# A change to a kernel

A Trainium2 kernel in raw Bass. Each change is traced through the code before it is run; then its result is given, and at the end why.

## The inputs

From the reference program:

~~~python
D_MODEL = 2048
BATCH = 1
SEQ = 256
DEPTH = 1
HEAD_DIM = 64
Q_BLOCK = 128
A_GROUPS = ((128, 1), (512, 4), (2048, 16))
A_HEADS_PER_GROUP = 4
A_HEADS = A_HEADS_PER_GROUP * len(A_GROUPS)
B_HEADS = 8
B_KV_HEADS = 2
B_WINDOW = 128
C_HEADS = 12
C_KV_HEADS = 2
CMP_BLOCK = 32
CMP_STRIDE = 16
CMP_HIDDEN = 256
SLC_BLOCK = 64
SLC_TOPK = 16
C_WINDOW = 512
N_BRANCHES = 3
D_FF = 5632
RMS_EPS = 1e-6
NEG_INF = -1e30
A_OUT = A_HEADS_PER_GROUP * HEAD_DIM
B_OUT = B_HEADS * HEAD_DIM
C_OUT = C_HEADS * HEAD_DIM
A_QKV_COLS = 3 * A_HEADS * HEAD_DIM
B_Q_COLS = B_HEADS * HEAD_DIM
B_KV_COLS = 2 * B_KV_HEADS * HEAD_DIM
C_Q_COLS = C_HEADS * HEAD_DIM
C_KV_COLS = 6 * C_KV_HEADS * HEAD_DIM
C_GATE_COLS = 3 * C_HEADS
GATE_COLS = N_BRANCHES * D_MODEL
IN_COLS = A_QKV_COLS + B_Q_COLS + B_KV_COLS + C_Q_COLS + C_KV_COLS + C_GATE_COLS + GATE_COLS
DEPTH_2 = 2
GRID_W = 64
D_MIX = D_MODEL
N_MIXERS = 4
D_GROUP = D_MIX // N_MIXERS
N_NA_HEADS = D_GROUP // HEAD_DIM
def setup_inputs(seed=0):
    out = dict(first_inputs(seed))
    for name, value in second_inputs(seed + 1).items():
        if name != "x":
            out[name + "_2"] = value
    return out
def setup_inputs(seed=0):
    import zlib
    import numpy as np
    out = dict(_drawn_inputs(seed))
    spreads = {}
    factors = {'qk_gain': 3.149,
     'sinks': 8.0,
     'cmp_pos': 8.0,
     'ffn2_norm': 2.83,
     'norm_g_2': 8.0,
     'b_ada_2': 7.006,
     'na_rel_bias_2': 8.0,
     'conv_b_2': 8.0,
     'conv_ln_g_2': 8.0,
     'conv_ln_b_2': 8.0,
     'final_g_2': 5.523}
    for name, (base, spread) in spreads.items():
        noise = np.random.default_rng([zlib.crc32(name.encode()), seed]).standard_normal(out[name].shape)
        drawn = base * np.exp(spread * noise) if base else spread * noise
        out[name] = __import__('jax').numpy.asarray(drawn.astype(out[name].dtype))
    for name, factor in factors.items():
        out[name] = (out[name] * factor).astype(out[name].dtype)
    return out
~~~

## The kernel

This version passes the check below. Parts that the changes do not touch are left out, as marked.

~~~python
from contextlib import ExitStack
from math import prod
import numpy as np
import concourse.bass as bass
from concourse import mybir
F32 = mybir.dt.float32
F32R = mybir.dt.float32r
ALU = mybir.AluOpType
ACT = mybir.ActivationFunctionType
AXX = mybir.AxisListType.X
P = 128
S = 256
TT = S // P
D = 2048
DC = D // P
FF = 5632
FC = FF // P
DH = 64
EPS = 1e-6
W2 = 2 * P
KC = 4
SLAB = KC * W2
RING = 4
SPLIT_FFN, SPLIT_MIX = 4, 3
WN, WK = 512, 2
DOWN = FC // WK
NCMP, CMP_STRIDE, CMP_END = 15, 16, 31
TAPS = 31
SHIFT = 16
SQUARE = 32
GU_GROUPS, DOWN_GROUPS = FF // WN, D // WN
GU_SLABS = 16 * GU_GROUPS
FFN_SLABS, FFN_GROUPS = GU_SLABS + DOWN * DOWN_GROUPS, GU_GROUPS + DOWN_GROUPS
PROJ, GATES, BRANCH, OUTG = 18, 24, 24, D // WN
BR_SLABS = 4 + 8 + 16
MIX_SLABS = 4 * PROJ + 1 + 8 + 4 * GATES + BR_SLABS + 8 * OUTG
MIX_GROUPS = PROJ + 1 + GATES + BRANCH + OUTG
PIECE = 26
LAY_SLABS, LAY_GROUPS = 4 * PIECE + 4 + 8 * OUTG, PIECE + 4 + OUTG
S_F1, S_MIX = 0, FFN_SLABS
S_F2 = S_MIX + MIX_SLABS
S_LAY = [S_F2 + FFN_SLABS, S_F2 + FFN_SLABS + LAY_SLABS]
S_END = S_LAY[1] + LAY_SLABS
G_F1, G_MIX = 0, FFN_GROUPS
G_F2 = G_MIX + MIX_GROUPS
G_LAY = [G_F2 + FFN_GROUPS, G_F2 + FFN_GROUPS + LAY_GROUPS]
# ... lines 47 to 50 left out
    for first, groups, ups in ((G_F1, FFN_GROUPS, GU_GROUPS), (G_MIX, MIX_GROUPS, 0), (G_F2, FFN_GROUPS, GU_GROUPS),
                               (G_LAY[0], LAY_GROUPS, 0), (G_LAY[1], LAY_GROUPS, 0)):
        start = 1 - pairs[-1] if pairs else 0
        pairs += [1 - start] * ups + [(start + i) % 2 for i in range(groups - ups)]
    return pairs
PAIR = bank_pairs()
# ... lines 57 to 62 stand in the diff
    late = ADA_LOADS - ADA_EARLY
    return early + [GU_SLABS + 9 + m * (DOWN * DOWN_GROUPS - 24) // late for m in range(late)]
ADA_AT = ada_places()
# ... lines 66 to 69 left out
S_CG = proj_at(PROJ)
S_GATES = S_CG + 1
CGW = DH
# ... lines 73 to 122 left out
    half = DH // 2
# ... lines 124 to 155 left out
AT = 2 * SLAB
SILU = AT + 2 * FC * S
ADA_RING = SILU + 2 * WN
# ... lines 159 to 162 left out
CRAW, CBLK, CHID = GT + 4096, GT + 4608, GT + 5568
# ... lines 164 to 188 left out
LATE_AT = SILU
UN = max(DIST + MIX_END - BASE_END, ADA_ACC + 2 * WN)
LNX = LPT
YRS = LPT + 512
# ... lines 193 to 198 stand in the diff
assert RES + TT * D <= LSQ
assert LATE_AT + CONST_COLS - MIX_END <= UN
RAW_GROUPS = 2
XW = S + 2
# ... lines 203 to 211 left out
    def mark(self, *key):
        key = key[0] if len(key) == 1 else key
        self.n += 1
        self.marks[key] = self.n
        return self.handle, 1
    def after(self, *key):
        key = key[0] if len(key) == 1 else key
        return self.handle, self.marks[key] if self.final else 1
def build(nc, a, out, const, marks, final):
    ctx = ExitStack()
    with ctx:
# ... lines 223 to 226 left out
        def sem(name):
            return ctx.enter_context(nc.semaphore(name))
# ... lines 229 to 232 left out
        hx = sbr("h_split", [P, 2, DC, S])
        kcs = sb("kcs", [P, 3, NCMP])
        stage = sb("stage", [P, RING, SLAB])
# ... lines 236 to 243 left out
        rstd = sb("rstd", [P, 6, TT])
# ... lines 245 to 260 left out
        def over(name, shape, dtype, at):
            return nc.alloc_sbuf_tensor_at(name, shape, dtype, offset=arena_at + 4 * at)
        ws = over("split_slabs", [P, SPLIT_FFN, 2, SLAB], F32R, 0)
        narrow_ws = over("narrow_split_slabs", [P, SPLIT_MIX, 2, SLAB], F32R, SHIFT)
        u_at = SHIFT + 3 * 2 * SLAB
        U = over("U", [P, UN], F32, u_at)
# ... lines 267 to 272 stand in the diff
        raw_last = over("raw_split_last", [P, XW], F32R, u_at + SILU)
        shift_out = sb("shift_out", [P, 2])
        norm_split = over("norm_split", [P, 2, 2, 2 * S], F32R, u_at + LEB)
        osp = over("heads_split", [P, 12, 2, S], F32R, u_at + OSP)
        msp = over("merged_split", [P, 2, DC, S], F32R, u_at + MSP)
        ps = ctx.enter_context(nc.psum_tensor("ps", [P, 8, 512], F32))
        def u(start, *shape):
            v = U[0:shape[0], start:start + prod(shape[1:])]
            if len(shape) == 3:
                v = v.rearrange("p (a b) -> p a b", a=shape[1])
            if len(shape) == 4:
                v = v.rearrange("p (a b c) -> p a b c", a=shape[1], b=shape[2])
            return v
        def cst(name, rows=P):
# ... lines 287 to 322 left out
        ident_in, const_in, gain_in, par_in, mix_in, late_in, small_in, final_in, out_done = (sem(n) for n in (
            "ident_in", "const_in", "gain_in", "par_in", "mix_in", "late_in", "small_in", "final_in", "out_done"))
        bias_sp, bias_pool, partner_in = sem("bias_sp"), sem("bias_pool"), sem("partner_in")
        gate_row_in, gate_in = sem("gate_row_in"), sem("gate_in")
        gate_row = nc.dram_tensor("gate_row", (2, D), F32, kind="Internal").ap()
        x_in = [sem(f"x_in{b}") for b in range(4)]
        x_first = sem("x_first")
        slab_in = [sem(f"slab_in{k}") for k in range(RING)]
        ada_in = [sem(f"ada_in{k}") for k in range(2)]
        slab_done = sem("slab_done")
        evacuated = sem("evacuated")
        silu_done = sem("silu_done")
# ... lines 335 to 340 stand in the diff
        joined = signal("raw_parts_joined")
        token_half, x_half, gained = (signal(n) for n in ("token_half", "x_half", "h_gained"))
        h_ready, turned, squared, mean_done, root_done, rstd_ready, scaled, rounded = (signal(n) for n in (
            "h_ready", "x_turned", "squared", "mean_done", "root_done", "rstd_ready", "scaled", "rounded"))
# ... lines 345 to 349 left out
        vec_out = signal("vector_results")
# ... lines 351 to 354 left out
        def rows(w, chunk0, n):
            return w.rearrange("(c p) n -> p c n", p=P)[:, chunk0:chunk0 + n, :]
        plain = set()
# ... lines 358 to 369 left out
        def paired_heads(w, col, per, j0):
            for k in range(DC // KC):
                n = len(slabs)
                view = stage_view(n, KC, W2)
                src = rows(w, k * KC, KC)[:, :, col:col + 2 * per * DH].rearrange("p c (g j d) -> p c g j d", g=2, j=per)
# ... lines 375 to 388 left out
        def stream():
# ... lines 390 to 410 left out
            for w, per, kc_ in ((a["w_branch_b"][0], 4, 4), (a["w_branch_c"][0], 6, 3)):
                src = w.rearrange("(g j d) n -> g d j n", g=2, j=per)
# ... lines 413 to 434 left out
        for n, parts in enumerate(slabs):
            _count[n % RING] += 16 * len(parts)
            loaded.append(_count[n % RING])
        out_slabs = {n for l in range(2) for n in range(S_LAY[l] + LAY_SLABS - 8 * OUTG, S_LAY[l] + LAY_SLABS)}
        in_wide_ring = lambda n: n < S_MIX or S_F2 <= n < S_LAY[0] or n in out_slabs
        stage_starts = (S_F1, S_F2 - 8 * OUTG, S_F2, S_LAY[0] + LAY_SLABS - 8 * OUTG, S_END - 8 * OUTG)
        by_vector = {n for n in wide if (n + (n > S_CG)) % 2 and n - max(s for s in stage_starts if s <= n) >= 4}
# ... lines 442 to 447 stand in the diff
        last_branch = S_F2 - 8 * OUTG - 1
        for n in range(len(slabs)):
            if n in (S_F1, S_MIX, S_F2, S_LAY[0], min(out_slabs), S_LAY[1] + LAY_SLABS - 8 * OUTG):
# ... lines 451 to 466 left out
            if n == S_F2 + 3:
                before[n] = max(before[n], last_branch)
            _user[slot[n]] = _last = n
            _k += 1
        def slab_loaded(n):
            return slab_in[n % RING], loaded[n]
# ... lines 473 to 479 stand in the diff
            return sum(prod(dst.shape[1:]) * dst.shape[0] for dst, _ in slabs[n]) // P
        def acc(g):
            return ps[:, 2 * PAIR[g], :]
        def acc2(g):
            return ps[:, 2 * PAIR[g]:2 * PAIR[g] + 2, :]
        def gate_acc(f):
            return 1 - PAIR[(G_F1, G_F2)[f]]
# ... lines 487 to 596 left out
        def _(sp):
# ... lines 598 to 655 left out
            for l in range(2):
                for n in range(S_LAY[l], S_LAY[l] + LAY_SLABS):
# ... lines 658 to 671 left out
                    if l == 1 and n == S_LAY[l] + 4 * PIECE + 16:
                        sp.wait_ge(*h_ready.after("cat", 1, 2))
# ... lines 674 to 683 left out
        @block.gpsimd
        def _(pool):
            def rest(n):
# ... lines 687 to 692 stand in the diff
                if (l, b) == (0, 3):
                    m1 = DC - 1
                    nc.gpsimd.tensor_tensor(plain_h[:, m1, :], raw_part(l, 0, m1)[:, 0:S].bitcast(F32), raw_part(l, 1, m1)[:, 0:S].bitcast(F32), ALU.add
                                            ).then_inc(*joined.mark(l, "last"))
                lo_at = raw_views[l][2]
                parts = [raw_views[l][0][:, at + m0 * XW:at + m1 * XW].rearrange("p (c w) -> p c w", c=m1 - m0)[:, :, 0:S].bitcast(F32) for at in (0, lo_at)]
                nc.gpsimd.tensor_tensor(plain_h[:, m0:m1, :], parts[0], parts[1], ALU.add).then_inc(*joined.mark(l, b))
            for n in range(S_END):
                for l in range(2):
                    if n == S_LAY[l] + 2:
                        pool.wait_ge(slab_done, S_LAY[l])
# ... lines 704 to 706 left out
                if n == S_MIX + 8:
                    pool.wait_ge(slab_done, S_MIX)
# ... lines 709 to 711 left out
                        pool.dma_start(w2[:, kv], a["cmp_w2"][0, kv].rearrange("(c p) n -> p c n", p=P)).then_inc(mix_in, 16)
                if n == S_LAY[0] + MASKED:
                    pool.wait_ge(slab_done, S_LAY[0])
# ... lines 715 to 721 stand in the diff
                        pool.wait_ge(*gained.after(3 + l, 3, 1))
                        if l == 1:
                            pool.wait_ge(*h_ready.after("cat", 0, 2))
# ... lines 725 to 730 left out
                        for k in range(4):
                            nc.gpsimd.tensor_tensor(nbias[:, 2 * k:2 * k + 2], bias_windows(k), mask, ALU.add).then_inc(*pool_out.mark(l, k))
        @block.tensor
        def _(pe):
            mm = nc.tensor.matmul
            def transpose(dst, src):
                n = src.shape[0]
                return nc.tensor.transpose(dst, src, ident[0:n, 0:n])
# ... lines 739 to 742 left out
            def split_passes(bank, n, moving, first, last, chunks=KC, width=W2, col0=0, outs=2):
# ... lines 744 to 752 left out
                for c in range(outs):
                    for kk in range(chunks):
                        at = col0 + c * P
                        ins = mm(bank[:, c * S:(c + 1) * S], w[1][:, kk, at:at + P], moving(kk, 0),
                                 start=False, stop=last and c == outs - 1 and kk == chunks - 1)
                return ins
            def value_passes(bank, n, k):
# ... lines 760 to 767 left out
                for T in range(TT):
                    for kk in range(KC):
                        ins = mm(bank[:, T * W2:(T + 1) * W2], hx[:, 0, KC * k + kk, T * P:(T + 1) * P], w[1][:, kk, :],
# ... lines 771 to 790 left out
            def head_gates(g, n):
# ... lines 792 to 798 left out
                for kk in range(DC):
                    ins = mm(acc(g)[0:CGW, 0:S], w[1][:, kk, :], hx[:, 0, kk, :], start=False, stop=kk == DC - 1)
# ... lines 801 to 833 left out
            def first_product(g, n, r):
                def passes(k, which, i, first=False, last=False):
                    w = slab_part(n + k, which).rearrange("p (c w) -> p c w", c=KC)
                    for c in range(2):
                        for kk in range(KC):
                            ins = mm(acc(g)[:, c * S:(c + 1) * S], w[:, kk, c * P:(c + 1) * P], hx[:, i, KC * k + kk, :],
                                     start=first and c == 0 and kk == 0, stop=last and c == 1 and kk == KC - 1)
                    return ins
                def high(k):
# ... lines 843 to 845 left out
                    pe.wait_ge(*slab_split(n + k))
                    passes(k, 1, 0)
                def low(k):
                    pe.wait_ge(*h_ready.after(r, k))
                    passes(k, 0, 1, last=k == 3).then_inc(slab_done, 1)
# ... lines 851 to 856 left out
            def wide_passes(pair, n, stationary, first, last):
                w = [slab_part(n, i).rearrange("p (c w) -> p c w", c=WK) for i in range(2)]
                pe.wait_ge(hi_done, nth[n])
# ... lines 860 to 864 left out
                pe.wait_ge(*slab_split(n))
                for kk in range(WK):
                    for T in range(TT):
# ... lines 868 to 873 stand in the diff
                    for kk in range(WK):
                        for T in range(TT):
                            ins = mm(ps[:, 2 * pair + T, :], hx[:, k, kk, T * P:(T + 1) * P], w[i][:, kk, :],
                                     start=first and kk == 0, stop=False)
                    return ins
                pe.wait_ge(hi_done, nth[n])
# ... lines 880 to 882 left out
                pe.wait_ge(*h_ready.after(0, 0, "first"))
                sweep(0, 1)
                pe.wait_ge(*slab_split(n))
                sweep(1, 0).then_inc(slab_done, 1)
            def last_passes(pair, n, stationary, r):
                w = [slab_part(n, i).rearrange("p (c w) -> p c w", c=WK) for i in range(2)]
                pe.wait_ge(hi_done, nth[n])
                for T in range(TT):
# ... lines 891 to 895 left out
                    for kk in range(WK):
                        ins = mm(ps[:, 2 * pair + T, :], stationary(kk, 0)[:, T * P:(T + 1) * P], w[1][:, kk, :],
                                 start=False, stop=kk == WK - 1)
                    ins.then_inc(*(token_half.mark(r) if T == 0 else (slab_done, 1)))
            def tail_passes(pair, n, stationary, r):
                for T in range(TT):
                    for k in range(TAIL):
# ... lines 903 to 910 left out
                        for kk in range(WK):
                            ins = mm(ps[:, 2 * pair + T, :], stationary(k, kk, 0)[:, T * P:(T + 1) * P], w[1][:, kk, :],
# ... lines 913 to 937 left out
            def ffn(f, s0, g0, r):
                def between(i):
                    if i == ADA_AT[-1] + ADA_FOLD:
                        ada_fold(f)
                for j in range(GU_GROUPS):
                    for side in range(2):
                        if side == 0 and j > 0:
                            pe.wait_ge(silu_done, GU_GROUPS * f + j)
                        elif g0 + j > 0:
                            pe.wait_ge(evacuated, g0 + j if side else g0 - 1)
                        for q in range(8):
                            n = s0 + 16 * j + 8 * side + q
                            if (f, j, side, q) == (0, 0, 0, 0):
                                opening_passes(gate_acc(f), n)
# ... lines 952 to 957 stand in the diff
                            if (f, j, side, q) == (0, 0, 1, 5):
                                turn_late_params()
                            if (f, j, side, q) == (1, 0, 0, 1):
                                turn_x(2, 3)
                            between(n - s0)
                s1, g1 = s0 + GU_SLABS, g0 + GU_GROUPS
# ... lines 964 to 976 stand in the diff
                        else:
                            wide_passes(PAIR[g1 + d], n, act_, q == 0, q == DOWN - 1)
                        between(n - s0)
# ... lines 980 to 1318 left out
        def _(act):
            fn = nc.scalar.activation
            def chained(ins, *key):
                ins.then_inc(*act_out.mark(*key))
                act.wait_ge(*act_out.after(*key))
# ... lines 1324 to 1331 left out
            cursor = [0]
            def rounded_part(n):
                return fn(slab_part(n, 0, size(n)), stage[:, n % RING, 0:size(n)], ACT.Copy)
# ... lines 1335 to 1341 stand in the diff
                        rounded_part(m).then_inc(hi_done, 1)
                    cursor[0] += 1
            square_n = [0]
            def squares(r, b, tokens=range(TT)):
# ... lines 1346 to 1358 left out
            def rstd_of(r):
                act.wait_ge(*mean_done.after(r))
                fn(root[:, r % 2, :], meansq[:, r % 2, :], ACT.Sqrt, bias=eps, scale=1.0 / D).then_inc(*root_done.mark(r))
# ... lines 1362 to 1375 left out
            def shift_h(r, b, shift):
                act.wait_ge(*scaled.after(r, b))
                act.wait_ge(slab_done, S_LAY[r - 3] + 4 * RAW_GROUPS - 4 + b + 1)
                for c in range(4):
                    m = 4 * b + c
                    last = fn(hx[:, 0, m, :], plain_h[:, m, :], ACT.Identity, bias=shift[:, m:m + 1])
                    if c % 2:
                        last.then_inc(*gained.mark(r, b, c // 2))
            def silu(f, j, s0, r):
# ... lines 1385 to 1398 stand in the diff
                act.wait_ge(*act_out.after("labs"))
                fn(lgt[:, 1, :], lgt[:, 0, :], ACT.Exp, scale=-1.0).then_inc(*act_out.mark("lexp"))
                act.wait_ge(*vec_out.after("par", 2))
                fn(cact[:, :], pcol("c_2", 0, DC), ACT.Silu).then_inc(*act_out.mark("cact"))
            def ffn_act(f, s0, g0, r):
# ... lines 1404 to 1411 stand in the diff
                            squares(2, 3)
                        if (f, j, q) == (1, 0, 7):
                            rstd_of(2)
                        if (f, j, q) == (0, 0, 8):
# ... lines 1416 to 1429 stand in the diff
                        if f == 0:
                            round_h(1, i // DOWN - 1, pcol("mix_norm", 0, DC))
                        else:
                            round_raw(0, i // DOWN - 1)
# ... lines 1434 to 1660 left out
        def _(dve):
            v = nc.vector
            def chained(ins, *key):
                ins.then_inc(*vec_out.mark(*key))
                dve.wait_ge(*vec_out.after(*key))
# ... lines 1666 to 1671 left out
                chained(v.tensor_scalar(half, meansq[:, r % 2, :], -0.5 / D, -0.5 * EPS, ALU.mult, ALU.add), "half", r)
# ... lines 1673 to 1682 left out
                chained(v.tensor_scalar(half, mean_T, -0.5 / D, -0.5 * EPS, ALU.mult, ALU.add), "half", 5, T)
# ... lines 1684 to 1702 left out
            def turn_block(r, b, a, ks=range(P // SQUARE)):
# ... lines 1704 to 1708 left out
                for k in ks:
                    part = slice(k * SQUARE, (k + 1) * SQUARE)
# ... lines 1711 to 1713 left out
            def shift_columns(l, ranges):
                for m0, m1 in ranges:
# ... lines 1716 to 1722 left out
                    src = mod[:, l, m0:m1].unsqueeze(2).broadcast_to([P, n, XW - S])
# ... lines 1724 to 1733 left out
            def scale_h(l, b):
# ... lines 1735 to 1737 left out
                part, spread = plain_h[:, 4 * b:4 * b + 4, :], ps[:, 5, 0:S].unsqueeze(1).broadcast_to([P, 4, S])
# ... lines 1739 to 1776 left out
            def slab_lo(n):
                if n in by_vector:
                    dve.wait_ge(hi_done, nth[n])
                    v.tensor_tensor(slab_part(n, 1), stage[:, n % RING, :], slab_part(n, 0).bitcast(F32), ALU.subtract).then_inc(lo_vec, 1)
            def ada(f, m):
                b, k = m // 8, m % 8
# ... lines 1783 to 1789 stand in the diff
                    dve.wait_ge(ada_load, ADA_LOADS * f + m)
                    ins = v.scalar_tensor_tensor(total, w[:, 0, :], cact[:, 2 * k:2 * k + 1], total, ALU.mult, ALU.add)
                ins.then_inc(ada_step, 1)
                dve.wait_ge(ada_step, ADA_LOADS * f + m + 1)
                sums = ada_total if k == 7 else total
                v.scalar_tensor_tensor(sums, w[:, 1, :], cact[:, 2 * k + 1:2 * k + 2], total, ALU.mult, ALU.add).then_inc(ada_load, 1)
                if k == 7:
                    dve.wait_ge(ada_load, ADA_LOADS * f + m + 1)
                    v.transpose(total, ada_total).then_inc(ada_turned, 1)
                    dve.wait_ge(ada_turned, ADA_GROUPS * f + b + 1)
                    v.reduce_sum(ada_sums[:, 16 * b:16 * b + 16], total.rearrange("p (i r) -> p i r", r=SQUARE), AXX).then_inc(ada_summed, 1)
# ... lines 1801 to 1807 left out
            def ffn_vec(f, s0, g0, r):
                def gated(j):
                    at = GU_GROUPS * f + j
                    dve.wait_ge(slab_done, s0 + 16 * j + 16)
                    dve.wait_ge(silu_done, at + 1)
                    sil = u(SILU, P, TT, WN)
# ... lines 1814 to 1839 stand in the diff
                            ada(f, m)
                def residual(d):
                    xs, sums = x[:, :, d * WN:(d + 1) * WN], acc2(g0 + GU_GROUPS + d)
                    if d < DOWN_GROUPS - 1:
                        dve.wait_ge(slab_done, s0 + GU_SLABS + DOWN * (d + 1))
                        v.scalar_tensor_tensor(xs, sums, 0.5, xs, ALU.mult, ALU.add).then_inc(evacuated, 1)
                    else:
                        dve.wait_ge(*token_half.after(r + 1))
                        v.scalar_tensor_tensor(xs[:, 0], sums[:, 0], 0.5, xs[:, 0], ALU.mult, ALU.add).then_inc(*x_half.mark(r + 1))
                        dve.wait_ge(slab_done, s0 + GU_SLABS + DOWN * (d + 1))
                        v.scalar_tensor_tensor(xs[:, 1], sums[:, 1], 0.5, xs[:, 1], ALU.mult, ALU.add).then_inc(evacuated, 1)
                for j in range(GU_GROUPS):
                    for q in range(16):
# ... lines 1853 to 1862 stand in the diff
                            rstd_of(r)
                        if (f, j, q) == (0, 0, 13):
                            late_params()
                        if (f, j, q) == (0, 1, 1):
                            dve.wait_ge(*act_out.after("cact"))
                        if f == 0 and 2 <= j < 7 and q == 1:
                            log_sigmoid(j - 2)
                for i in range(DOWN * DOWN_GROUPS):
# ... lines 1871 to 1880 stand in the diff
                        shift_columns(0, ((0, DC - 1), (DC - 1, DC)))
                    if i >= DOWN and 4 <= i % DOWN < 8:
                        turn_block(r + 1, i // DOWN - 1, i % DOWN - 4)
                    if i >= DOWN and i % DOWN == 11:
# ... lines 1885 to 1890 left out
            def modulation(f):
                dve.wait_ge(ada_folded, f + 1)
                folded = ps[:, 4, 0:16 * ADA_GROUPS].rearrange("p (c a) -> p c a", a=P // SQUARE)
                for a in range(P // SQUARE):
                    part = slice(a * SQUARE, (a + 1) * SQUARE)
# ... lines 1896 to 2010 left out
            def scale_rows(un):
                E, T = un["E"], un["T"]
# ... lines 2013 to 2421 left out
~~~

## The check

Each version is built for the chip and then run in the instruction-level simulator with its race detector on. The run must end, and the outputs must be finite and agree with the reference within bounds. A version can fail by a data race, a semaphore race, a deadlock, NaN or inf, wrong values, a read of memory that it has not written, or a refusal by the build. The simulator fills memory that was never written with NaN and refuses most reads of bytes that still belong to an earlier tile.

## Change 1, to the kernel above

~~~diff
--- before.py
+++ after.py
@@ -57,6 +57,11 @@
 ADA_GROUPS, ADA_LOADS = 12, 96
 ADA_FOLD = 4
 ADA_EARLY = 64
+STR_SLABS, STR_GROUPS = (3, 5, 7), range(1, 9)
+STR_COLS = WN // 2
+BY_VECTOR = (10, 15)
+TURN_ACT = {4: (0, 0), 6: (0, 1), 8: (1, 0), 9: (1, 1)}
+ROUND_ACT, REST_ACT = (8, 11), (8, 12)
 def ada_places():
     free = [i for i in range(25, GU_SLABS) if i % 16 not in range(3, 9)]
     early = [free[m * len(free) // ADA_EARLY] for m in range(ADA_EARLY)]
@@ -193,6 +198,11 @@
 TAIL = 3
 FINAL_PARTS = ((0, 0, 1024), (0, 1024, 2048), (1, 0, 512), (1, 512, 1024), (1, 1024, 1536), (1, 1536, 2048))
 LGT = 8192
+HELD = 4 * STR_GROUPS[-1] * S
+PLAIN_RING = AT - SHIFT + HELD
+COMB = AT - SHIFT + FC * S + HELD
+JOIN = PLAIN_RING
+assert 2 * 2 * 3 * STR_COLS <= FC * S - HELD and 2 * 4 * len(STR_SLABS) * P <= FC * S - HELD
 MSP = GT + 16 * S
 GATE_B, FINAL_B, DIAG, RES = 0, 8192, CT, CY
 assert YRS + S <= LATE_AT and FINAL_B + D <= CT and DIAG + 2 * WN <= UPAD
@@ -267,6 +277,8 @@
         ats = over("act_split", [P, 2, FC * S], F32R, u_at + AT - SHIFT)
         blocks_r = sbr("blocks_split", [P, P])
         squares_split = over("squares_split", [P, 2, 2, 2 * S], F32R, u_at + SQ_SPLIT)
+        comb = over("combined_split", [P, 2, 4, len(STR_SLABS) * P], F32R, u_at + COMB)
+        pws = over("plain_split", [P, 2, 2, 3 * STR_COLS], F32R, u_at + PLAIN_RING)
         raw_views = [(nc.alloc_sbuf_tensor_at("raw_split_0", [P, DC * S + DC * XW], F32R, offset=hx_at),
                       nc.alloc_sbuf_tensor_at("raw_plain_0", [P, DC * S + DC * XW], F32, offset=hx_at), DC * S),
                      (over("raw_split_1", [P, 2 * DC * XW], F32R, u_at + RAW), over("raw_plain_1", [P, 2 * DC * XW], F32, u_at + RAW), DC * XW)]
@@ -335,6 +347,8 @@
         hi_done, lo_pool, lo_vec = sem("hi_done"), sem("lo_pool"), sem("lo_vec")
         act_hi, act_lo = sem("act_hi"), sem("act_lo")
         act_turned = sem("act_turned")
+        slab_summed, plain_hi, plain_lo = sem("slab_summed"), sem("plain_hi"), sem("plain_lo")
+        gate_copied, gate_summed, comb_hi, comb_ready = sem("gate_copied"), sem("gate_summed"), sem("comb_hi"), sem("comb_ready")
         ada_step, ada_load = sem("ada_step"), sem("ada_load")
         ada_turned, ada_summed, ada_folded = sem("ada_turned"), sem("ada_summed"), sem("ada_folded")
         block_turned = signal("block_turned")
@@ -442,6 +456,10 @@
         by_vector |= {n for l in range(2) for n in range(S_LAY[l], S_LAY[l] + 4 * PIECE) if n - S_LAY[l] not in RAW_BY_POOL}
         by_vector |= {S_F2 + 1, S_F2 + 3}
         by_vector -= {s + 16 * j + 5 for s in (S_F1, S_F2) for j in range(1, GU_GROUPS + 1)}
+        summed = [s + 16 * j + q for s in (S_F1, S_F2) for j in STR_GROUPS for q in STR_SLABS]
+        nth_sum = {n: k + 1 for k, n in enumerate(summed)}
+        by_vector -= {s + 16 * j + q for s in (S_F1, S_F2) for j in STR_GROUPS for q in range(16) if q not in BY_VECTOR}
+        by_vector |= set(summed)
         by_vector |= {proj_at(p) + 2 for p in range(1, PROJ)} | {S_GATES + 4 * p + 2 for p in range(GATES)}
         by_vector |= {S_LAY[l] + LAY_SLABS - 8 * OUTG + k for l in range(2) for k in (0, 1, 3)}
         nth, nth_pool, nth_vec, slot, before, _user, _k = {}, {}, {}, {}, {}, {}, 0
@@ -473,7 +491,16 @@
         def slab_split(n):
             return (lo_vec, nth_vec[n]) if n in by_vector else (lo_pool, nth_pool[n])
         def released(n):
+            if n in nth_sum:
+                return plain_lo, nth_sum[n]
             return (slab_done, n + 1) if n in plain else slab_split(n)
+        def plain_part(n, which):
+            return pws[:, nth_sum[n] % 2, which, :]
+        def sums_of(n):
+            up = PAIR[G_F1 if n < S_MIX else G_F2]
+            return ps[:, 2 * up:2 * up + 2, :].rearrange("p b w -> p (b w)")
+        def col_blocks(v):
+            return v.rearrange("p (b w) -> p b w", w=STR_COLS)
         def slab_part(n, which, width=SLAB):
             return (ws if in_wide_ring(n) else narrow_ws)[:, slot[n], which, 0:width]
         def size(n):
@@ -687,6 +714,11 @@
                 pool.wait_ge(hi_done, nth[n])
                 nc.gpsimd.tensor_tensor(slab_part(n, 1, size(n)), stage[:, n % RING, 0:size(n)],
                                         slab_part(n, 0, size(n)).bitcast(F32), ALU.subtract).then_inc(lo_pool, 1)
+            def rest_plain(n):
+                pool.wait_ge(plain_hi, nth_sum[n])
+                pool.wait_ge(slab_summed, nth_sum[n])
+                nc.gpsimd.tensor_tensor(plain_part(n, 1), stage[:, n % RING, STR_COLS:SLAB],
+                                        plain_part(n, 0).bitcast(F32), ALU.subtract).then_inc(plain_lo, 1)
             def join_raw(l, b):
                 pool.wait_ge(*h_ready.after("raw", l, b))
                 m0, m1 = 4 * b, 4 * b + 4
@@ -715,7 +747,9 @@
                     pool.wait_ge(ada_folded, 2)
                     pool.dma_start(U[:, LATE_AT:LATE_AT + CONST_COLS - MIX_END], const[:, MIX_END:CONST_COLS]
                                    ).then_inc(late_in, 16)
-                if n not in plain and n not in by_vector:
+                if n in nth_sum:
+                    rest_plain(n)
+                elif n not in plain and n not in by_vector:
                     rest(n)
                 for l in range(2):
                     if n == S_LAY[l] + MASKED:
@@ -868,6 +902,33 @@
                         ins = mm(ps[:, 2 * pair + T, :], stationary(kk, 0)[:, T * P:(T + 1) * P], w[1][:, kk, :],
                                  start=False, stop=last and kk == WK - 1)
                 ins.then_inc(slab_done, 1)
+            def summed_passes(pair, n, q, first, last):
+                m = STR_SLABS.index(q)
+                whole = [col_blocks(plain_part(n, i)) for i in range(2)]
+                sums = [col_blocks(slab_part(n, i)) for i in range(2)]
+                def tokens(kk, T):
+                    return lambda i: hx[:, i, WK * q + kk, T * P:(T + 1) * P]
+                def combined(s):
+                    return lambda i: comb[:, i, s, m * P:(m + 1) * P]
+                low, high = slice(0, STR_COLS), slice(STR_COLS, WN)
+                of_plain = ((tokens(0, 0), ps[:, 4, low]), (combined(3), ps[:, 2 * pair, low]), (tokens(1, 0), ps[:, 2 * pair, high]))
+                of_sums = ((combined(0), ps[:, 5, low]), (combined(1), ps[:, 5, high]), (combined(2), ps[:, 4, high]),
+                           (tokens(1, 1), ps[:, 2 * pair + 1, high]))
+                pe.wait_ge(plain_hi, nth_sum[n])
+                for k, (stationary, sums_to) in enumerate(of_plain):
+                    for i in range(2):
+                        mm(sums_to, stationary(i), whole[0][:, k, :], start=first and k == 0 and i == 0, stop=False)
+                pe.wait_ge(hi_done, nth[n])
+                for k, (stationary, sums_to) in enumerate(of_sums):
+                    for i in range(2):
+                        mm(sums_to, stationary(i), sums[0][:, k, :], start=first and k == 0 and i == 0, stop=False)
+                pe.wait_ge(plain_lo, nth_sum[n])
+                for k, (stationary, sums_to) in enumerate(of_plain):
+                    mm(sums_to, stationary(0), whole[1][:, k, :], start=False, stop=last and k == 2)
+                pe.wait_ge(*slab_split(n))
+                for k, (stationary, sums_to) in enumerate(of_sums):
+                    ins = mm(sums_to, stationary(0), sums[1][:, k, :], start=False, stop=last and k > 0)
+                ins.then_inc(slab_done, 1)
             def opening_passes(pair, n):
                 w = [slab_part(n, i).rearrange("p (c w) -> p c w", c=WK) for i in range(2)]
                 def sweep(i, k, first=False):
@@ -952,6 +1013,12 @@
                                 continue
                             if j == 0 and side == 0 and (q % 2 == 0 or (f, q) == (0, 1)):
                                 pe.wait_ge(*h_ready.after(r, q // 2))
+                            if n in nth_sum:
+                                if (j, q) == (STR_GROUPS[0], STR_SLABS[0]):
+                                    pe.wait_ge(comb_ready, f + 1)
+                                summed_passes(gate_acc(f), n, q, q == STR_SLABS[0], q == 7)
+                                between(n - s0)
+                                continue
                             wide_passes(PAIR[g0] if side else gate_acc(f), n, lambda kk, i, q=q: hx[:, i, WK * q + kk, :], q == 0, q == 7)
                             if (f, j, side) == (0, 0, 0) and q in (1, 2):
                                 turn_first(1 + q)
@@ -964,13 +1031,13 @@
                 for d in range(DOWN_GROUPS):
                     if d == 0:
                         pe.wait_ge(silu_done, GU_GROUPS * (f + 1))
-                        pe.wait_ge(act_lo, GU_GROUPS * (f + 1) - 1)
+                        pe.wait_ge(act_lo, 2 * (GU_GROUPS * (f + 1) - 1))
                     else:
                         pe.wait_ge(evacuated, g1 + d - 1)
                     for q in range(DOWN):
                         n = s1 + DOWN * d + q
                         if d == 0 and q == DOWN - 2:
-                            pe.wait_ge(act_lo, GU_GROUPS * (f + 1))
+                            pe.wait_ge(act_lo, 2 * GU_GROUPS * (f + 1))
                         act_ = lambda kk, i, q=q: ats[:, i, (WK * q + kk) * S:(WK * q + kk + 1) * S]
                         if (d, q) == (DOWN_GROUPS - 1, DOWN - 1):
                             last_passes(PAIR[g1 + d], n, act_, r + 1)
@@ -1335,7 +1402,16 @@
             def round_upto(n):
                 while cursor[0] <= min(n, len(slabs) - 1):
                     m = cursor[0]
-                    if m not in plain:
+                    if m in nth_sum:
+                        k = nth_sum[m]
+                        act.wait_ge(*slab_loaded(m))
+                        if k > 2:
+                            act.wait_ge(slab_done, summed[k - 3] + 1)
+                        fn(plain_part(m, 0), stage[:, m % RING, STR_COLS:SLAB], ACT.Copy).then_inc(plain_hi, 1)
+                        act.wait_ge(slab_done, before[m] + 1)
+                        act.wait_ge(slab_summed, k)
+                        fn(slab_part(m, 0), sums_of(m), ACT.Copy).then_inc(hi_done, 1)
+                    elif m not in plain:
                         act.wait_ge(*slab_loaded(m))
                         if before[m] is not None:
                             act.wait_ge(slab_done, before[m] + 1)
@@ -1385,14 +1461,27 @@
                 act.wait_ge(slab_done, s0 + 16 * j + 8)
                 act.wait_ge(*rstd_ready.after(r))
                 if f + j > 0:
-                    act.wait_ge(act_turned, GU_GROUPS * f + j)
+                    act.wait_ge(act_turned, 2 * (GU_GROUPS * f + j))
                 for T in range(TT):
                     last = fn(u(SILU, P, TT, WN)[:, T, :], ps[:, 2 * gate_acc(f) + T, :], ACT.Silu, scale=rstd[:, r, T:T + 1])
                 last.then_inc(silu_done, 1)
-            def round_act(f, j):
-                act.wait_ge(act_turned, GU_GROUPS * f + j + 1)
-                for k in range(2):
-                    fn(ats[:, 0, (4 * j + 2 * k) * S:(4 * j + 2 * k + 2) * S], ps[:, 6 + k, :], ACT.Copy).then_inc(act_hi, 1)
+            def copy_gate(f, j, s0):
+                act.wait_ge(slab_done, s0 + 16 * j + 8)
+                act.wait_ge(act_turned, 2 * (GU_GROUPS * f + j))
+                fn(u(SILU + STR_COLS, P, STR_COLS), ps[:, 4, 0:STR_COLS], ACT.Copy).then_inc(gate_copied, 1)
+            def silu_summed(f, j, r):
+                act.wait_ge(gate_summed, len(STR_GROUPS) * f + j - STR_GROUPS[0] + 1)
+                for T in range(TT):
+                    half = u(SILU, P, TT, WN)[:, T, :]
+                    last = fn(half, half, ACT.Silu, scale=rstd[:, r, T:T + 1])
+                last.then_inc(silu_done, 1)
+            def round_combined(f):
+                act.wait_ge(*vec_out.after("combined", f))
+                fn(comb[:, 0, :, :].rearrange("p s m -> p (s m)"), u(COMB + 4 * len(STR_SLABS) * P, P, 4 * len(STR_SLABS) * P), ACT.Copy
+                   ).then_inc(comb_hi, 1)
+            def round_act(f, j, k):
+                act.wait_ge(act_turned, 2 * (GU_GROUPS * f + j) + k + 1)
+                fn(ats[:, 0, (4 * j + 2 * k) * S:(4 * j + 2 * k + 2) * S], ps[:, 7, :], ACT.Copy).then_inc(act_hi, 1)
             def late_params():
                 act.wait_ge(small_in, SMALL)
                 fn(lgt[:, 0, :], logit[:, :, :].rearrange("p a b -> p (a b)"), ACT.Abs).then_inc(*act_out.mark("labs"))
@@ -1404,8 +1493,8 @@
                 for j in range(GU_GROUPS):
                     for q in range(16):
                         round_upto(s0 + 16 * j + q)
-                        if j > 0 and q == 10:
-                            round_act(f, j - 1)
+                        if j > 0 and q in ROUND_ACT:
+                            round_act(f, j - 1, ROUND_ACT.index(q))
                         if (f, j) == (0, 0) and q in (5, 6):
                             squares(0, q - 3)
                         if (f, j, q) == (1, 0, 5):
@@ -1416,14 +1505,20 @@
                             act.wait_ge(const_in, 16)
                             fn(blocks_r[:, :], blocks, ACT.Copy).then_inc(*act_out.mark("blocks"))
                             rstd_of(0)
-                        if q == 11:
+                        if j not in STR_GROUPS and q == 11:
                             silu(f, j, s0, r)
+                        if j == 0 and q == 12:
+                            round_combined(f)
+                        if j in STR_GROUPS and q == 11:
+                            copy_gate(f, j, s0)
+                        if j in STR_GROUPS and q == 14:
+                            silu_summed(f, j, r)
                         if (f, j, q) == (0, 0, 15):
                             late_params()
                 for i in range(DOWN * DOWN_GROUPS):
                     round_upto(s0 + GU_SLABS + i)
-                    if i == 10:
-                        round_act(f, GU_GROUPS - 1)
+                    if i in ROUND_ACT:
+                        round_act(f, GU_GROUPS - 1, ROUND_ACT.index(i))
                     if i >= DOWN and i % DOWN == 6:
                         squares(r + 1, i // DOWN - 1)
                     if i >= DOWN and i % DOWN == 10:
@@ -1783,7 +1878,7 @@
                 dve.wait_ge(ada_in[m % 2], 16 * ((ADA_LOADS * f + m) // 2 + 1))
                 if k == 0 and ADA_GROUPS * f + b >= 1:
                     dve.wait_ge(ada_summed, ADA_GROUPS * f + b)
-                w, total = u(ADA_RING, P, 2, WK, WN)[:, m % 2], ps[:, 5, :]
+                w, total = u(ADA_RING, P, 2, WK, WN)[:, m % 2], ps[:, 6, :]
                 if k == 0:
                     ins = v.tensor_scalar(total, w[:, 0, :], cact[:, 0:1], None, ALU.mult)
                 else:
@@ -1814,26 +1909,77 @@
                     for T in range(TT):
                         last = v.scalar_tensor_tensor(sil[:, T, :], acc2(g0)[:, T, :], rstd[:, r, T:T + 1], sil[:, T, :], ALU.mult, ALU.mult)
                     last.then_inc(evacuated, 1)
-                def turn_act(j, a):
-                    rows = slice(a * SQUARE, (a + 1) * SQUARE)
-                    src = u(SILU, P, TT, WN).rearrange("p t (c w) -> p t c w", c=4)
-                    dst = ps[:, 6:8, :].rearrange("p k (c t s) -> p t (k c) s", c=2, t=TT)
-                    if a == 0:
+                def turn_act(j, k, half):
+                    if (k, half) == (0, 0):
                         dve.wait_ge(evacuated, g0 + j + 1)
-                    for b in range(P // SQUARE):
-                        turned_rows = slice(b * SQUARE, (b + 1) * SQUARE)
-                        last = v.transpose(dst[turned_rows, :, :, rows], src[rows, :, :, turned_rows])
-                    if a == P // SQUARE - 1:
+                    if (k, half) == (1, 0):
+                        dve.wait_ge(act_lo, 2 * (GU_GROUPS * f + j) + 1)
+                    for a in (2 * half, 2 * half + 1):
+                        rows = slice(a * SQUARE, (a + 1) * SQUARE)
+                        src = u(SILU, P, TT, WN).rearrange("p t (c w) -> p t c w", c=4)[:, :, 2 * k:2 * k + 2, :]
+                        dst = ps[:, 7, :].rearrange("p (c t s) -> p t c s", c=2, t=TT)
+                        for b in range(P // SQUARE):
+                            turned_rows = slice(b * SQUARE, (b + 1) * SQUARE)
+                            last = v.transpose(dst[turned_rows, :, :, rows], src[rows, :, :, turned_rows])
+                    if half:
                         last.then_inc(act_turned, 1)
-                def rest_act(j):
-                    at = GU_GROUPS * f + j
-                    for k in range(2):
-                        part = slice((4 * j + 2 * k) * S, (4 * j + 2 * k + 2) * S)
-                        dve.wait_ge(act_hi, 2 * at + k + 1)
-                        last = v.tensor_tensor(ats[:, 1, part], ps[:, 6 + k, :], ats[:, 0, part].bitcast(F32), ALU.subtract)
+                def rest_act(j, k):
+                    at, part = GU_GROUPS * f + j, slice((4 * j + 2 * k) * S, (4 * j + 2 * k + 2) * S)
+                    dve.wait_ge(act_hi, 2 * at + k + 1)
+                    last = v.tensor_tensor(ats[:, 1, part], ps[:, 7, :], ats[:, 0, part].bitcast(F32), ALU.subtract)
                     last.then_inc(act_lo, 1)
+                def turns(j, i):
+                    if i in REST_ACT:
+                        rest_act(j, REST_ACT.index(i))
+                    if i in TURN_ACT:
+                        turn_act(j, *TURN_ACT[i])
+                def sum_slab(n):
+                    j, q = divmod(n - s0, 16)
+                    dve.wait_ge(*slab_loaded(n))
+                    if q == STR_SLABS[0]:
+                        dve.wait_ge(evacuated, g0 + j)
+                    else:
+                        dve.wait_ge(*slab_split(n - q + STR_SLABS[STR_SLABS.index(q) - 1]))
+                    whole, sums = col_blocks(stage[:, n % RING, :]), col_blocks(sums_of(n))
+                    chained(v.tensor_tensor(sums[:, 0:2, :], whole[:, 0:1, :].broadcast_to([P, 2, STR_COLS]), whole[:, 1:3, :], ALU.subtract), "sum1", n)
+                    chained(v.tensor_tensor(sums[:, 2, :], whole[:, 2, :], sums[:, 0, :], ALU.subtract), "sum2", n)
+                    v.tensor_tensor(sums[:, 3, :], whole[:, 3, :], sums[:, 2, :], ALU.subtract).then_inc(slab_summed, 1)
+                def rest_sums(n):
+                    dve.wait_ge(hi_done, nth[n])
+                    v.tensor_tensor(slab_part(n, 1), sums_of(n), slab_part(n, 0).bitcast(F32), ALU.subtract).then_inc(lo_vec, 1)
+                def combine():
+                    n = len(STR_SLABS)
+                    dve.wait_ge(*h_ready.after(r, 3))
+                    both = u(JOIN, P, n, WK * S)
+                    for k, q in enumerate(STR_SLABS):
+                        parts = [hx[:, i, WK * q:WK * q + WK, :].bitcast(F32).rearrange("p c s -> p (c s)") for i in range(2)]
+                        last = v.tensor_tensor(both[:, k, :], parts[0], parts[1], ALU.add)
+                    chained(last, "joined", f)
+                    a11, a21, a12, a22 = (both[:, :, k * P:(k + 1) * P] for k in range(4))
+                    s1, s3, s2, s4 = (u(COMB + (4 + s) * n * P, P, n, P) for s in range(4))
+                    v.tensor_tensor(s3, a21, a11, ALU.subtract)
+                    chained(v.tensor_tensor(s1, a21, a22, ALU.add), "comb1", f)
+                    chained(v.tensor_tensor(s2, s1, a11, ALU.subtract), "comb2", f)
+                    v.tensor_tensor(s4, a12, s2, ALU.subtract).then_inc(*vec_out.mark("combined", f))
+                def rest_combined():
+                    n = 4 * len(STR_SLABS) * P
+                    dve.wait_ge(comb_hi, f + 1)
+                    v.tensor_tensor(comb[:, 1, :, :].rearrange("p s m -> p (s m)"), u(COMB + n, P, n),
+                                    comb[:, 0, :, :].rearrange("p s m -> p (s m)").bitcast(F32), ALU.subtract).then_inc(comb_ready, 1)
+                def sum_gate(j):
+                    dve.wait_ge(gate_copied, len(STR_GROUPS) * f + j - STR_GROUPS[0] + 1)
+                    part, pair = u(SILU, P, 4, STR_COLS), 2 * gate_acc(f)
+                    fifth = col_blocks(ps[:, 5, :])
+                    chained(v.tensor_tensor(part[:, 2, :], part[:, 1, :], ps[:, 4, STR_COLS:WN], ALU.add), "gate2", f, j)
+                    chained(v.tensor_tensor(part[:, 0:4:3, :], part[:, 2:3, :].broadcast_to([P, 2, STR_COLS]), fifth, ALU.add), "gate3", f, j)
+                    chained(v.tensor_tensor(part[:, 2, :], part[:, 3, :], fifth[:, 0, :], ALU.add), "gate4", f, j)
+                    v.tensor_tensor(u(SILU, P, TT, WN), u(SILU, P, TT, WN), ps[:, pair:pair + 2, :], ALU.add).then_inc(gate_summed, 1)
                 def between(i):
-                    if f == 0 or i not in (1, 3):
+                    if s0 + i - 1 in nth_sum:
+                        rest_sums(s0 + i - 1)
+                    if s0 + i in nth_sum:
+                        sum_slab(s0 + i)
+                    elif f == 0 or i not in (1, 3):
                         slab_lo(s0 + i)
                     for m in range(ADA_LOADS):
                         if ADA_AT[m] == i:
@@ -1853,10 +1999,14 @@
                         if j > 0 and q == 3:
                             gated(j - 1)
                         between(16 * j + q)
-                        if j > 0 and 4 <= q < 8:
-                            turn_act(j - 1, q - 4)
-                        if j > 0 and q == 11:
-                            rest_act(j - 1)
+                        if j > 0:
+                            turns(j - 1, q)
+                        if j in STR_GROUPS and q == 12:
+                            sum_gate(j)
+                        if j == 0 and q == 11:
+                            combine()
+                        if j == 0 and q == 12:
+                            rest_combined()
                         if (j, q) == (0, 7):
                             mean(r)
                         if (j, q) == (0, 9):
@@ -1871,10 +2021,8 @@
                     if i == 3:
                         gated(GU_GROUPS - 1)
                     between(GU_SLABS + i)
-                    if 4 <= i < 8:
-                        turn_act(GU_GROUPS - 1, i - 4)
-                    if i == 11:
-                        rest_act(GU_GROUPS - 1)
+                    if i < DOWN:
+                        turns(GU_GROUPS - 1, i)
                     if i >= DOWN and i % DOWN == 3:
                         residual(i // DOWN - 1)
                     if f == 1 and i == DOWN + 3:
~~~

### Trace

1. Hunks in order.
- Constants: `STR_SLABS` (3,5,7), `STR_GROUPS` 1..8, `STR_COLS` 256, schedule tables.
- Arena: `HELD`, `PLAIN_RING`, `COMB`, `JOIN`, inside the memory of `ats`.
- Tensors `comb` and `pws`, both F32R.
- Seven semaphores: `slab_summed`, `plain_hi`, `plain_lo`, `gate_copied`, `gate_summed`, `comb_hi`, `comb_ready`.
- `by_vector` edited; `summed`, `nth_sum`.
- `released`, `plain_part`, `sums_of` (up pair of PSUM), `col_blocks`.
- GpSimd: `rest_plain`.
- PE: `summed_passes` on banks 4, 5 and the gate pair; `act_lo` counts doubled.
- ACT: `round_upto` branch, `copy_gate`, `silu_summed`, `round_combined`, `round_act` in two halves on bank 7.
- DVE: `ada` total moves from bank 5 to 6; `turn_act` and `rest_act` use bank 7 in halves; `sum_slab`, `rest_sums`, `combine`, `rest_combined`, `sum_gate` are new.

2. Does the seven-product algebra close? Call the stage blocks B11, B12, B21, B22. `sum_slab` gives s0=B11-B12, s1=B11-B21, s2=B21-s0, s3=B22-s2. `combine` gives S1=A21+A22, S3=A21-A11, S2=S1-A11, S4=A12-S2, stored in order S1,S3,S2,S4. With the columns swapped this is Winograd's form. Bank 4 low is P1=A11·B12 and bank 4 high is P6=S2·s2. Bank 5 low is P5=S1·s0 and bank 5 high is P7=S3·s1. The pair takes S4·B21 in C11, A12·B22 in C12 and A22·s3 in C22. Then `copy_gate` puts P1 in C12; "gate2" gives P1+P6. "gate3" gives C11=P1+P6+P5 and C22=P1+P6+P7, since `0:4:3` picks parts 0 and 3. "gate4" gives C21=C22+P5. The final add brings the pair. All four blocks are right, signs included.

3. Are the accumulation flags right? At q=3, bank 4 low has start on k=0, i=0. The Trainium skill's PSUM page says this clears the bits of the whole bank, so bank 4 high, written later without start, overwrites and then adds. Bank 5 low starts before bank 5 high. Gate pair banks were started by q=0. The last stops fall on bank 2·pair high, 5 high, 4 high and 2·pair+1 high, the last write to each bank. Closed.

4. Can the up pair hold sums safely? `sum_slab` at q=3 waits `evacuated, g0 + j`, which `gated(j-1)` reaches just before `between`. For q=5 and 7 it waits `slab_split` of the previous summed slab, increased by `rest_sums` at q=4 and 6, after ACT's `hi_done`. PE starts the up side only after q=7's `slab_split`, so both readers are done. No bank has two engines at once.

5. Stage release: `released` gives `plain_lo`. `rest_plain` waits `plain_hi` and `slab_summed`, so ACT, DVE and GpSimd have all read the stage. ACT reads the sums from PSUM, not from the stage. Two plain slots: k=3 reuses k=1's, guarded by `slab_done, summed[k - 3] + 1` = `summed[0]+1`. For k=4 it is `summed[1]+1`. The last, k=24 of f=0, waits for `summed[21]`. Closed.

6. Arena. `HELD`=8192, `FC * S`=11264, gap 3072 words. `pws` is 2·2·768=3072 and `comb` is 2·4·384=3072; both fit exactly. `ats` for groups 0..7 stays below 8192. Group 8's `round_act` runs at j=9 after `gated(8)` has waited for all group-8 slabs, so PE has finished with both. `JOIN` takes 1536 words of the ring; ACT's first plain write comes after `round_combined` waited for "combined", so DVE's joined reads are over. `comb[:, 1]` starts at `COMB`+1536, the same words as `u(COMB + n)`, with n=1536. In the second FFN `combine` waits `h_ready.after(r, 3)`, which follows the mixer output. The squares staging position `SQ_SPLIT` and any parameter staging before `late_params` are in omitted lines.

7. Activation turn counts. For at=GU_GROUPS·f+j, turns end at q=6 and q=9 of the next group, giving 2at+1 and 2at+2. ACT at q=8 and q=11 waits those. DVE rests at q=8 and q=12. At q=8, `rest_act(j,0)` precedes `turn_act(1,0)`, whose wait 2at+1 is then met. Bank 7 is refilled only after ACT's copy and DVE's subtraction. The last group uses i=4..12 of the down phase; PE asks 2·10=20 first and 22 at q=20, and chunks 40..43 are group 10's. Closed.

8. Deadlock over one middle group, j=4. DVE q=3 needs slabs up to 63 done and silu of j=3; ACT issued that at q=14, after DVE's `sum_gate` at q=12. ACT q=3 waits `slab_summed`, then feeds `hi_done`; DVE q=4 takes it. ACT q=7 waits slab 3 done and `sum_slab(7)`. ACT q=8 `round_act` waits DVE q=6. ACT q=11 `copy_gate` waits PE slab 7, needing `rest_sums(7)` at DVE q=8, and turns at DVE q=9. DVE q=12 waits `gate_copied`; ACT q=14 waits `gate_summed`. Every edge points backward. `gate_copied` targets run 1..8 then 9..16, as does `gate_summed`.

9. `lo_vec` order: `rest_sums(n)` precedes the work of slab n+1, so increments ascend with `nth_vec`. The set is edited before `nth_vec` is filled. `comb_ready` reaches f+1 at j=0; PE waits it at j=1, q=3.

10. SILU memory: `copy_gate` waits `act_turned` 2(GU·f+j), so the transposes of group j-1 have read it. `sum_gate` and the in-place Silu are chained by `gate_copied` and `gate_summed`. PE reuses banks 4 and 5 only after `silu_done` for that group.

11. Operand rules: each DVE operation has at most one PSUM input (`sum2`: stage and sums; `gate3`: SBUF and bank 5). PSUM writes are 4-byte. GpSimd touches only stage and `pws`. All starts are partition 0 apart from the 32-square transposes, which have one input.

12. Is bank 6 free for `ada`? In the gate/up phase, yes: `turn_act` left it and `ada` first runs at i≥25. In the down phase `ada` runs at i=9,11,...,71 while `turn_block` turns x at i=26..29, 48..51 and 70..73. Its destination is in omitted lines. If that is bank 6, an open total is overwritten. The printed code does not show it. `ada_fold` writes bank 4 late in the down phase, after the last `sum_gate` read.

13. Weighing: algebra, flags, counts, slot reuse and arena sizes all close on printed lines. The riskiest new access is the sums in the up pair, closed by `slab_split` in `summed_passes` and `evacuated` in `sum_slab`. The residual risk is the unseen user of bank 6 or of the upper `ats` words. The forecast is that it passes, with moderate confidence.

Verdict before the run: it passes the check (chance of passing: 62 in 100).

### Result

The version passed the check. It also gave the right result on a Trainium2 chip.

## Why change 1 passed

A near version failed with a data race:

~~~text
RaceCondition: Single-core race (core 0)
WRITE(ps) without proper synchronization with prior op READ(ps) which is DVE instruction #46, but this WRITE is only synchronized with DVE instructions through #45.
Prior Instruction I-30075 : DVE TensorScalarPtr wait:S[silu_done]>=1 out=[dt.float32@U_52_set+24576:[[28672, 128], [1, 512]]] in=[dt.float32@ps_set+1024:[[4096, 128], [1, 512]], dt.float32@rstd_set:[[12, 128], [1, 1]], dt.float32@U_52_set+24576:[[28672, 128], [1, 512]]] op0=AluOpType.mult reverse0=False op1=AluOpType.mult reverse1=False apply_transpose=False is_tensor_scalar_addr=False is_scalar_tensor_tensor=True is_tensor_tensor_scan=False negate_second_output=False 
[cut]
~~~

From that version to this one (the hunks that bear on the fault; 4 others are left out):

~~~diff
--- before.py
+++ after.py
@@ -1934,5 +1935,10 @@
                         turn_act(j, *TURN_ACT[i])
                 def sum_slab(n):
+                    j, q = divmod(n - s0, 16)
                     dve.wait_ge(*slab_loaded(n))
+                    if q == STR_SLABS[0]:
+                        dve.wait_ge(evacuated, g0 + j)
+                    else:
+                        dve.wait_ge(*slab_split(n - q + STR_SLABS[STR_SLABS.index(q) - 1]))
                     whole, sums = col_blocks(stage[:, n % RING, :]), col_blocks(sums_of(n))
                     chained(v.tensor_tensor(sums[:, 0:2, :], whole[:, 0:1, :].broadcast_to([P, 2, STR_COLS]), whole[:, 1:3, :], ALU.subtract), "sum1", n)
~~~

The sums are written into the up pair, which `gated(j - 1)` has just read on the same engine. The order rests on `dve.wait_ge(evacuated, g0 + j)` in `sum_slab`. For j=1 in the first FFN it asks for 1, the count that `gated(0)` raises with its T=1 instruction.

The near version lacked that line. Its message names a DVE read at `ps_set+1024` with `wait:S[silu_done]>=1`. `PAIR[G_F1]` is 1, so 1024 is the start of bank 2, and `U` at 24576 is `SILU` (2048+22528). That read is the T=0 instruction of `gated(0)`. The cut message does not name the writer. Likely it is the "sum1" write of slab 19, whose `sums[:, 0:2, :]` fill bank 2.

The deciding rule is that DVE program order alone does not protect a bank read from a later DVE write. The message shows the checker demanding this. The Trainium skill's VectorE page warns that its DRAIN is not a data fence, but measures only read-after-write.

The `slab_split` wait for q=5 and 7 and the `act_lo` wait before `turn_act(1, 0)` guard the same pattern against `rest_sums` and `rest_act`. No run isolates either.

The trace in hindsight. Step 4 decided the case: it names both waits in `sum_slab` and what raises each. Step 7 closed the similar reuse of bank 7 through `act_lo` at 2at+1. The recount agrees: `HELD` 8192, gap 3072, `pws` and `comb` 3072 each, join 1536, late `ada` at 9 to 71, PE asking 20 and then 22. Step 6 left `SQ_SPLIT`, and step 12 the destination of `turn_block`, to left-out lines. The pass and the correct chip run show no failure from either, though the lines stay unseen.

To carry over. When a change writes DVE results over PSUM words that an earlier DVE instruction reads, find a semaphore wait or an explicit drain that covers that reader's completion, and count a wait's target for the first reuse.
